# A change to a kernel

A Trainium2 kernel in raw Bass. Each change is traced through the code before it is run; then its result is given, and at the end why.

## The inputs

From the reference program:

~~~python
D_MODEL = 1024
BATCH = 1
SEQ = 128
DEPTH = 2
DEC_BATCH = 1
DEC_SEQ = 256
PAST_LEN = 128
GRID_W = 64
HEAD_DIM = 64
ATTN_HEADS = 8
ATTN_KV_HEADS = 2
ATTN_GROUP = ATTN_HEADS // ATTN_KV_HEADS
DIFF_HEADS = 4
DIFF_QK_DIM = 2 * HEAD_DIM
DIFF_V_DIM = 2 * HEAD_DIM
RWKV_HEADS = 8
RWKV_HEAD_DIM = 64
BRANCH_WIDTH = 512
W_LORA = 64
A_LORA = 64
G_LORA = 128
D_FF = 2816
Q_BLOCK = 128
N_BRANCH = 3
N_MOD = 9
ROPE_THETA = 10000.0
ROPE_AXIS_DIM = HEAD_DIM // 2
DEEPNORM_ALPHA = (2.0 * DEPTH) ** 0.25
DEEPNORM_BETA = (8.0 * DEPTH) ** -0.25
LN_EPS = 1e-5
RMS_EPS = 1e-6
RWKV_GN_EPS = 64e-5
A_Q_W = ATTN_HEADS * HEAD_DIM
A_KV_W = ATTN_KV_HEADS * HEAD_DIM
B_QK_W = DIFF_HEADS * DIFF_QK_DIM
B_V_W = DIFF_HEADS * DIFF_V_DIM
C_IN_W = 3 * BRANCH_WIDTH + 2 * W_LORA + 2 * A_LORA + G_LORA
IN_SPLITS = (N_BRANCH * D_MODEL, A_Q_W, A_KV_W, A_KV_W, B_QK_W, B_QK_W, B_V_W, C_IN_W)
IN_WIDTH = sum(IN_SPLITS)
kernel_name = 'hybrid_flow_prefix_trunk'
~~~

The reference program's inputs, by name, type and shape:

~~~text
x_prompt: float32 [1, 128, 1024]
x_sample: float32 [1, 256, 1024]
cache_attn_k: float32 [1, 2, 2, 128, 64]
cache_attn_v: float32 [1, 2, 2, 128, 64]
cache_diff_k: float32 [1, 2, 4, 128, 128]
cache_diff_v: float32 [1, 2, 4, 128, 128]
state_rwkv: float32 [1, 2, 2, 8, 64, 64]
c: float32 [1, 1024]
c_ctx: float32 [1024]
w_mod: float32 [2, 1024, 9216]
b_mod: float32 [2, 9216]
ln_g: float32 [2, 3, 1024]
ln_b: float32 [2, 3, 1024]
ffn_w_in: float32 [2, 2, 1024, 5632]
ffn_w_out: float32 [2, 2, 2816, 1024]
w_in: float32 [2, 1024, 7296]
qk_norm_g: float32 [2, 2, 64]
diff_lambda: float32 [2, 4, 64]
diff_subln_g: float32 [2, 128]
rwkv_mu: float32 [2, 1920]
rwkv_w0: float32 [2, 2, 512]
rwkv_w2: float32 [2, 2, 64, 512]
rwkv_a0: float32 [2, 2, 512]
rwkv_a2: float32 [2, 2, 64, 512]
rwkv_g2: float32 [2, 128, 512]
rwkv_k_k: float32 [2, 512]
rwkv_k_a: float32 [2, 512]
rwkv_r_k: float32 [2, 8, 64]
rwkv_gn_g: float32 [2, 512]
rwkv_gn_b: float32 [2, 512]
w_up: float32 [2, 3, 512, 1024]
w_out: float32 [2, 1024, 1024]
~~~

## The kernel

This version passes the check below. Parts that the changes do not touch are left out, as marked.

~~~python
import math
from contextlib import ExitStack
import numpy as np
import concourse.bass as bass
from concourse import mybir
ALU = mybir.AluOpType
ACT = mybir.ActivationFunctionType
AX_X = mybir.AxisListType.X
F32 = mybir.dt.float32
F32R = mybir.dt.float32r
D = 1024
KD = D // 128
# ... lines 13 to 15 left out
TOK = TP + TS
NCH = TOK // 128
# ... lines 18 to 25 left out
NB = BW // 128
# ... lines 27 to 33 left out
C_BLOCKS = 15
# ... lines 35 to 37 left out
CH = 64
NQ = TOK // CH
# ... lines 40 to 45 left out
ACC = 4
RAW, SPL, LOOK = 3, 4, 2
# ... lines 48 to 51 left out
LATE_Q = 15
CO_ID, CO_ONE, CO_BLK, CO_ROT, CO_SWAP = 0, 128, 256, 384, 512
# ... lines 54 to 116 left out
def plan_layer():
# ... lines 118 to 131 left out
    def up(br, mp):
        chunks.append(("u", br, mp))
        groups.append(("u", br, 2 * mp))
        groups.append(("u", br, 2 * mp + 1))
# ... lines 136 to 145 left out
    for unit in plan_fillers():
# ... lines 147 to 154 left out
        for mp in range(KD // 2):
# ... lines 156 to 161 left out
    chunk_no = {k: n for n, k in enumerate(chunks)}
# ... lines 163 to 167 left out
def plan_attention():
    units, set_turn, turn_unit = [], {}, []
# ... lines 170 to 183 left out
def mod_schedule():
    quads = N_MOD * KD // 4
    units = 2 * quads
    first, late = 8, 6
    steps = 2 * NF
    inner = units - first - late
    after = [first + -(-inner * (i + 1) // steps) for i in range(steps)]
# ... lines 191 to 193 left out
def build(nc, I, O):
    chunk_no, group_no, group_end = plan_layer()
    units, set_turn, turn_unit = plan_attention()
    chunk_list = list(chunk_no)
    NCHUNK = len(chunk_list)
    NQUAD, mod_first, mod_after = mod_schedule()
    fillers = plan_fillers()
# ... lines 201 to 205 left out
    with glob:
        def sb(name, shape, dt=F32, ctx=glob):
            return ctx.enter_context(nc.sbuf_tensor(name, shape, dt))
# ... lines 209 to 220 left out
        lt = sb("lt", [128, 2 * NQ, CH])
        with ExitStack() as same:
            raw = sb("raw", [128, RAW, 1024], ctx=same)
# ... lines 224 to 240 stand in the diff
        lam = sb("lam", [128, 12 + 2 * NQ])
        eps, half = lam[:, 8:12], lam[:, 12:12 + 2 * NQ].rearrange("p (d q) -> p d q", d=2)
        small = sb("small", [128, 16])
        half_bias = sb("half_bias", [128, 16])
        ln_st = sb("ln_st", [128, 24])
        ln_a = sb("ln_a", [128, 2, 2, KD])
        shift_c, delta_c, rstd_c = ln_st[:, 0:3], ln_st[:, 3:6], ln_st[:, 6:9]
# ... lines 248 to 251 left out
        heads2 = cst[:, CO_BLK:CO_BLK + 128].rearrange("p (h d) -> p h d", h=2)[:, :, 0]
# ... lines 253 to 264 left out
        with ExitStack() as mix:
            cmix = sb("cmix", [128, C_BLOCKS, TOK], ctx=mix)
            merged = sb("merged", [128, KD, TOK], ctx=mix)
            with ExitStack() as ph:
# ... lines 269 to 273 left out
                gate1 = sb("gate1", [128, KD, TOK], ctx=ph)
                br_hi = sb("br_hi", [128, NB, TOK], F32R, ph)
                br_lo = sb("br_lo", [128, NB, TOK], F32R, ph)
                gu = sb("gu", [128, 2, TOK], ctx=ph)
# ... lines 278 to 292 left out
            with ExitStack() as ph:
# ... lines 294 to 304 left out
                guc = sb("guc", [128, 2, TOK], ctx=ph)
                tl = sb("tl", [128, 2 * NQ, CH], ctx=ph)
                kk = sb("kk", [128, TOK], ctx=ph)
                osum = sb("osum", [128, TOK], ctx=ph)
                ksum = sb("ksum", [128, 2, TOK], ctx=ph)
                sg = sb("sg", [128, 2, TOK], ctx=ph)
                aa = sb("aa", [128, 2, TOK], ctx=ph)
                cs = sb("cs", [128, 2, TOK], ctx=ph)
# ... lines 313 to 324 stand in the diff
        pb = [glob.enter_context(nc.psum_tensor(f"pb{i}", [128, 512], F32)) for i in range(4)]
        raw_in = [sem(f"raw_in{i}") for i in range(RAW)]
        hi_done, lo_done, chunk_used = sem("hi_done"), sem("lo_done"), sem("chunk_used")
        acc_free = [sem(f"acc_free{i}") for i in range(ACC)]
# ... lines 329 to 340 left out
        pads, cin_ready, csum_ready, cmix_ready = (sem(n) for n in ("pads", "cin_ready", "csum_ready", "cmix_ready"))
        qsq_ready, qn_ready = sem("qsq_ready"), sem("qn_ready")
        rms_sums, rms_std, rms_inv, rms_spread = (sem(n) for n in ("rms_sums", "rms_std", "rms_inv", "rms_spread"))
        rot_done, rope_ready, swap_done, swap_ready = (sem(n) for n in ("rot_done", "rope_ready", "swap_done", "swap_ready"))
        cache_in, kt_done, kc_ready = (sem(n) for n in ("cache_in", "kt_done", "kc_ready"))
        vt_done, kout_t, kout_ready, kv_out = (sem(n) for n in ("vt_done", "kout_t", "kout_ready", "kv_out"))
        scored, max_done, exp_done, probs_ready = (sem(n) for n in ("scored", "max_done", "exp_done", "probs_ready"))
        probs_t, probs_t_ready, weighted_done = (sem(n) for n in ("probs_t", "probs_t_ready", "weighted_done"))
        tile_read, branch_hi, branch_ready = (sem(n) for n in ("tile_read", "branch_hi", "branch_ready"))
        sub_sq, sub_done = sem("sub_sq"), sem("sub_done")
        sig_done, gated, merged_done, merged_hi = (sem(n) for n in ("sig_done", "gated", "merged_done", "merged_hi"))
        lora_in, lora_act, vtok_t, vtok_ready = (sem(n) for n in ("lora_in", "lora_act", "vtok_t", "vtok_ready"))
        kk_sq, kk_ms, kk_std, rn_ready, rn_t, kk_ready = (
            sem(n) for n in ("kk_sq", "kk_ms", "kk_std", "rn_ready", "rn_t", "kk_ready"))
        lora_decay, decay_done, lora_rate, rate_done, sg_ready = (
            sem(n) for n in ("lora_decay", "decay_done", "lora_rate", "rate_done", "sg_ready"))
# ... lines 357 to 376 left out
            def done(ins, s):
                count[s.name] = count.get(s.name, 0) + 1
                ins.then_inc(s, 1)
                eng.wait_ge(s, count[s.name])
# ... lines 381 to 388 left out
        def wait_group(eng, key):
            eng.wait_ge(chunk_used, group_end[key] + 1)
        def free_sem(key):
            return acc_free[group_no[key] % ACC]
        def wait_freed(eng, key):
            eng.wait_ge(free_sem(key), group_no[key] // ACC + 1)
# ... lines 395 to 482 left out
        def pre_high(act, done, i, inside):
            act.wait_ge(raw_in[i], 16 * ((len(range(PRE + i, NCHUNK, RAW)) if inside else 0) + 1))
            if inside:
                act.wait_ge(chunk_used, NCHUNK)
# ... lines 487 to 552 left out
        with nc.Fori(0, DEPTH, hint_back_edge=True) as l:
# ... lines 554 to 559 left out
            def chunk_src(key):
# ... lines 561 to 571 left out
                if kind == "u":
                    _, br, mp = key
# ... lines 574 to 581 left out
            with nc.Block() as block:
                @block.sync
                def _(sy):
# ... lines 585 to 592 left out
                    def load_chunk(key):
                        n = chunk_no[key]
                        src, nk, nc_ = chunk_src(key)
                        if n < PRE:
                            return
                        if n >= RAW + PRE:
                            sy.wait_ge(lo_done, n - RAW + 1 - PRE)
                        sy.dma_start(raw[:, n % RAW, 0:nk * nc_].rearrange("p (k c) -> p k c", k=nk), src
                                     ).then_inc(raw_in[n % RAW], 16)
# ... lines 602 to 626 left out
                    stores = chunk_no[("g", 0, KD - 2)]
                    for n in range(mid + LOOK + 4, stores):
                        load_chunk(chunk_list[n])
                    for n in range(NB + 1):
                        wait_freed(sy, ("vt", n))
                    sy.dma_start(O["new_attn_v_l"][bass.ds(l, 1)].rearrange("l h p d -> p (l h) d"),
                                 va[:, 0, :].rearrange("p (h d) -> p h d", h=2)).then_inc(kv_out, 16)
                    sy.dma_start(O["new_diff_v_l"][bass.ds(l, 1)].rearrange("l h p d -> p (l h) d"),
                                 vb[:, 0, :].rearrange("p (h d) -> p h d", h=4)).then_inc(kv_out, 16)
                    sy.wait_ge(kout_ready, 2)
                    sy.dma_start(O["new_attn_k_l"][bass.ds(l, 1)].rearrange("l h p d -> p (l h) d"),
# ... lines 638 to 664 stand in the diff
                    for p in range(2 * MODR):
                        pre_load(sy, following, p, True)
                        load_chunk(chunk_list[late + p])
                    for n in range(late + 2 * MODR, NCHUNK):
                        load_chunk(chunk_list[n])
# ... lines 670 to 675 left out
                    sy.wait_ge(y_done, NCH)
                    sy.wait_ge(y_rest, NCH)
# ... lines 678 to 681 left out
                def _(pe):
                    def open_group(key):
                        g = group_no[key]
                        if g >= ACC:
                            pe.wait_ge(acc_free[g % ACC], g // ACC)
                    def open_chunk(key):
                        if chunk_no[key] >= PRE:
                            pe.wait_ge(lo_done, chunk_no[key] + 1 - PRE)
# ... lines 690 to 698 left out
                    def project(key, base=None, step=None, half=None):
# ... lines 700 to 709 left out
                        mm.then_inc(chunk_used, 1)
                    def project_first(keys, base):
# ... lines 712 to 714 left out
                        for k in range(KD):
                            pe.wait_ge(xm_ready, KD * base + k + 1)
                            for key in keys:
                                mm = mm3(gbank(key)[:, 0:TOK], weights(key, k * 128), xm_tile(k), k == 0, k == KD - 1)
                                if k == KD - 1:
                                    mm.then_inc(chunk_used, 1)
# ... lines 721 to 727 left out
                    def mod_unit(n):
                        Q, r, i = n // 2, n % 2, n - 2 * PRE_Q
                        late = Q >= LATE_Q
# ... lines 731 to 774 left out
                    def ffn(f):
# ... lines 776 to 785 left out
                        for m in range(KD):
                            open_group(("o", f, m))
                            for c in range(3):
# ... lines 789 to 795 left out
                                mm.then_inc(chunk_used, 1)
# ... lines 797 to 808 left out
                    def up(br, mp, hi, lo, half=None):
# ... lines 810 to 819 left out
                        mm.then_inc(chunk_used, 1)
# ... lines 821 to 850 left out
                    def expand(bank, by, col):
                        for c in range(NCH):
                            for hh in range(2):
                                mm = pe.matmul(bank[HALVES[hh], c * 128:(c + 1) * 128],
                                               by[:, c, col + hh:col + hh + 1].to_broadcast([128, CH]), ident, start=True, stop=True)
                        return mm
                    pe.wait_ge(lam_dot, 1)
                    pe.wait_ge(rms_inv, 1)
                    for i in range(5):
                        if i >= 1:
                            pe.wait_ge(qn_ready, i)
                        expand(pb[1], rq[:, i, :, :], 0).then_inc(rms_spread, 1)
# ... lines 863 to 885 left out
                    def scores(un):
# ... lines 887 to 889 left out
                        for n, e in un["sets"]:
                            if n >= 2:
                                pe.wait_ge(exp_done, n - 1)
# ... lines 893 to 906 left out
                    def turn(un, i=0):
                        u, t, slot = un["u"], un["turns"][i], un["sets"][i if un["tile"] < NB else 1][0] % 4
                        pe.wait_ge(probs_ready, t + 1)
                        if t >= 1:
                            pe.wait_ge(probs_t_ready, t)
                        if u >= 2 and units[u - 2]["last"] and units[u - 2]["tile"] >= NB:
                            pe.wait_ge(sub_done, units[u - 2]["tile"] - NB + 1)
                        for k in range(1 if un["c"] == 0 else 3):
                            mm = pe.transpose(pb[2][:, k * 128:(k + 1) * 128], pr[:, slot, k * 128:(k + 1) * 128], ident)
                        mm.then_inc(probs_t, 1)
                    def weigh(un):
# ... lines 918 to 922 left out
                        if un["first"] and tile > NB:
                            pe.wait_ge(rms_std, 1 + tile - NB)
                        elif un["first"] and tile >= 1:
                            pe.wait_ge(branch_ready, tile)
# ... lines 927 to 936 left out
                        mm.then_inc(weighted_done, 1)
                    def sub_sums(un):
                        pe.wait_ge(sub_sq, un["tile"] - NB + 1)
                        token_sums(0, t1, True).then_inc(rms_sums, 1)
                    def sub_spread_out(un):
                        pe.wait_ge(rms_inv, 1 + un["tile"] - NB + 1)
                        pe.wait_ge(probs_t_ready, min(un["turns"][0] + 2, len(turn_unit)))
                        spread(pb[2], rsub).then_inc(rms_spread, 1)
                    def filler(key, half):
# ... lines 946 to 950 left out
                        elif key[0] == "u":
                            if key[2] == 0:
                                pe.wait_ge(branch_ready, NB)
# ... lines 954 to 956 left out
                    for u, un in enumerate(units):
# ... lines 958 to 970 left out
                        if u >= 2 and units[u - 2]["last"] and units[u - 2]["tile"] >= NB:
                            sub_spread_out(units[u - 2])
                        if u >= 1:
                            weigh(units[u - 1])
                    def quads(out, lhs, rhs, start, stop):
                        for hp in HALVES:
                            mm = pe.matmul(out[hp], lhs[hp], rhs[hp], start=start, stop=stop, skip_group_check=True)
                        return mm
                    def turn_vtok(j):
# ... lines 980 to 1021 stand in the diff
                                pe.wait_ge(decay_done, 2 * j + 1)
                            elif j >= 3:
                                pe.wait_ge(out_done, j - 2)
                        pe.matmul(bank[:, 0:TOK], lora_w[HALVES[d], j * 128:(j + 1) * 128], cmix[HALVES[d], 12, :],
                                  start=True, stop=True).then_inc(lora_decay, 1)
# ... lines 1027 to 1033 stand in the diff
                        d, n, bank = p // 3, 6 * j + p, pb[(p + 2) % 4]
                        if p % 3 == 0:
                            pe.wait_ge(ab_ready, 2 * j + d + 1)
# ... lines 1037 to 1043 stand in the diff
                            pe.wait_ge(xt_ready, 2 * (NL + 1) * j - 3 + p)
                        for e in range(2):
                            q = (2 * p + e) % NQ
                            for i in range(2):
                                at = e * 4 * CH + i * 2 * CH
                                mm = quads(bank[:, at:at + 2 * CH], (bt, kt)[i][:, d, q * CH:(q + 1) * CH],
# ... lines 1050 to 1089 left out
                    def start_states(j):
                        pe.wait_ge(state_in, 32)
                        if j + 1 < NB:
                            pe.wait_ge(kk_ready, j + 2)
# ... lines 1094 to 1153 left out
                    def tile_sums(j):
                        pe.wait_ge(o_read, j + 1)
                        pe.matmul(acc[2][:, 0:TOK], blk, osum[:, :], start=True, stop=True).then_inc(gn_mean, 1)
                        pe.wait_ge(bonus_in, j + 1)
                        pe.wait_ge(snew_ready, j + 1)
                        pe.matmul(acc[3][:, 0:TOK], blk, guc[:, 0, :], start=True, stop=True).then_inc(bonus_sum, 1)
                    def tile_var(j):
                        pe.wait_ge(gn_taken, 3 * j + 1)
                        for c in range(NCH):
                            mm = pe.matmul(acc[2][:, 2 * c:2 * c + 2], guc[:, 1, c * 128:(c + 1) * 128], heads2, start=True, stop=True)
                        mm.then_inc(gn_var, 1)
                    def tile_root(j):
                        pe.wait_ge(gnr_ready, j + 1)
                        expand(acc[2], gnr, 0).then_inc(gnr_t, 1)
                    def tile_gate(j):
# ... lines 1169 to 1191 stand in the diff
                            prepare_decay(j + 1, 1)
                        gram(j, 2)
                        if old:
                            scan_update(s, 0)
                        turn_tok(j, 0, 0)
                        gram(j, 3)
# ... lines 1198 to 1281 left out
                def _(act):
                    link, done, freed = linker(act, ach)
                    nsplit = [PRE]
                    def splits_to(n):
                        for c in range(nsplit[0], min(n + 1, NCHUNK)):
                            act.wait_ge(raw_in[c % RAW], 16 * ((c - PRE) // RAW + 1))
                            if c >= SPL:
                                act.wait_ge(chunk_used, c - SPL + 1)
# ... lines 1290 to 1292 left out
                    def ahead(key):
                        splits_to(chunk_no[key] + LOOK)
# ... lines 1295 to 1359 left out
                    for i in range(C_BLOCKS):
# ... lines 1361 to 1363 left out
                        if i >= 3:
                            act.wait_ge(cmix_ready, i - 2)
                        link(act.activation(cin[:, i % 3, 1:1 + TP], gbank(key)[:, 0:TP], ACT.Copy))
                        freed(act.activation(cin[:, i % 3, 3 + TP:3 + TOK], gbank(key)[:, TP:TOK], ACT.Copy), key)
                    def take(key):
                        wait_group(act, key)
                        bank = gbank(key)[:, 0:TOK]
                        if key[0] == "g":
                            if key[1] == 2:
                                act.wait_ge(kv_out, 64)
                            gate = (merged, gate1, gate2)[key[1]]
                            freed(act.activation(gate[:, key[2], :], bank, ACT.Tanh, scale=0.5), key)
                        else:
                            freed(act.activation(qk[:, qk_keys.index(key), :], bank, ACT.Copy), key)
# ... lines 1378 to 1392 left out
                    act.wait_ge(cmix_ready, C_BLOCKS)
                    done(act.activation(cmix[:, 12, :], cmix[:, 12, :], ACT.Tanh), lora_act)
                    done(act.activation(cmix[:, 14, :], cmix[:, 14, :], ACT.Sigmoid), lora_act)
                    def copy_turned(un, i=0):
                        t, w = un["turns"][i], 128 if un["c"] == 0 else TOK
                        act.wait_ge(probs_t, t + 1)
                        if t >= 3:
                            act.wait_ge(weighted_done, turn_unit[t - 3] + 1)
                        done(act.activation(pT[:, t % 3, :, :].rearrange("p k t -> p (k t)")[:, 0:w], pb[2][:, 0:w], ACT.Copy
                                       ), probs_t_ready)
                    def exps(un):
                        w = 128 if un["c"] == 0 else TOK
                        for n, _ in un["sets"]:
                            act.wait_ge(max_done, n + 1)
                            if n >= 4:
                                act.wait_ge(probs_t, set_turn[n - 4] + 1)
                            done(act.activation(pr[:, n % 4, 0:w], pb[n % 2][:, 0:w], ACT.Exp, scale=SCALE,
                                           bias=st[:, n % 4, 1:2], accum_out=st[:, n % 4, 2:3]), exp_done)
                    def finish_a(un):
                        act.wait_ge(weighted_done, un["u"] + 1)
                        done(act.activation(br_hi[:, un["tile"], :], pb[3][:, 0:TOK], ACT.Copy), branch_hi)
                    def sub_square(un):
                        act.wait_ge(tile_read, un["tile"] - NB + 1)
                        done(act.activation(t1[:, :], t2[:, :], ACT.Square), sub_sq)
                    def sub_root(un):
                        act.wait_ge(rms_sums, 5 + un["tile"] - NB + 1)
                        done(act.activation(rsub[:, :], pb[3][:, 0:NCH], ACT.Sqrt, scale=1.0 / 128, bias=eps[:, 1:2]), rms_std)
                    def sub_high(un):
                        k = un["tile"] - NB
                        if k == 0:
                            act.wait_ge(chunk_used, chunk_no[("u", 0, KD // 2 - 1)] + 1)
                        act.wait_ge(sub_done, k + 1)
                        done(act.activation(br_hi[:, k, :], t2[:, :], ACT.Copy), branch_hi)
                    for u, un in enumerate(units):
# ... lines 1427 to 1432 left out
                        for key in fillers[u]:
                            if key[0] not in ("rot", "vt"):
                                ahead(key)
                        if 1 <= u <= NB * NCH:
                            copy_turned(units[u - 1], 1)
                        for key in fillers[u]:
                            if key[0] == "g":
                                take(key)
                        if sub:
                            sub_high(units[u - 2])
# ... lines 1443 to 1465 stand in the diff
                        j, d = g // 2, g % 2
# ... lines 1467 to 1473 stand in the diff
                        j, d = g // 2, g % 2
                        done(act.activation(kt[:, d, :], aa[:, d, :], ACT.Identity, scale=small[:, 12 + j:13 + j],
                                            bias=small[:, 8 + j:9 + j]), key_part)
                    def prepare_square(j):
# ... lines 1478 to 1484 stand in the diff
                        act.wait_ge(z_ready, g + 1)
                        link(act.activation((cs, sg)[d][:, d, :], zi[:, d, :], ACT.Exp, scale=-KAPPA))
                    def exp_writes(g):
                        d = g % 2
                        mine = (sg, cs)[d][:, d, :]
                        link(act.activation(mine, mine, ACT.Exp, scale=-KAPPA))
                    def exp_keys(g):
                        d = g % 2
                        link(act.activation(zi[:, d, :], zi[:, d, :], ACT.Exp, scale=KAPPA))
# ... lines 1494 to 1496 left out
                    def gram(j, p):
                        n, bank = 6 * j + p, pb[(p + 2) % 4]
                        if j >= 1 and p == 0:
                            act.wait_ge(ltm_ready, 2 * NL * j)
                        act.wait_ge(gram_done, n + 1)
                        done(act.activation(lt[:, 2 * p:2 * p + 2, :],
                                            bank[:, :].rearrange("p (u c) -> p u c", u=2)[:, :, 0:CH], ACT.Copy), lt_ready)
# ... lines 1504 to 1524 left out
                    def tile_square(j):
                        act.wait_ge(gn_moved, 2 * j + 1)
                        done(act.activation(guc[:, 1, :], osum[:, :], ACT.Square), gn_taken)
                    def tile_std(j):
                        act.wait_ge(gn_var, j + 1)
                        done(act.activation(gnr[:, :, :].rearrange("p c h -> p (c h)"), acc[2][:, 0:2 * NCH], ACT.Sqrt, scale=1.0 / HD,
                                            bias=eps[:, 2:3]), gn_taken)
                    def tile_affine(j):
                        act.wait_ge(gn_moved, 2 * j + 2)
                        done(act.activation(osum[:, :], osum[:, :], ACT.Identity, scale=par[:, 163 + j:164 + j],
                                            bias=par[:, 167 + j:168 + j]), gn_taken)
# ... lines 1536 to 1568 stand in the diff
                        copy_tok(j, 0, 0)
                        gram(j, 3)
                        if old:
                            scan_right(s, 1)
                        gram(j, 4)
                        copy_tok(j, 0, 1)
                        gram(j, 5)
# ... lines 1576 to 1651 left out
                def _(pool):
# ... lines 1653 to 1698 left out
                    for i in range(C_BLOCKS):
                        wait_freed(pool, ("c", i))
                        if i >= 2:
                            pool.wait_ge(cmix_ready, i - 1)
# ... lines 1703 to 1721 left out
                    def keys(g):
                        j, d = g // 2, g % 2
                        pool.wait_ge(key_raw, g + 1)
                        pool.wait_ge(kk_ready, j + 1)
# ... lines 1726 to 1741 left out
                    for j in range(NB):
                        nxt, old = j + 1 < NB, j >= 1
# ... lines 1744 to 1764 left out
                def _(dve):
# ... lines 1766 to 1774 left out
                    def ahead(key):
                        splits_to(chunk_no[key] + LOOK)
# ... lines 1777 to 1891 left out
                    dve.wait_ge(cmix_ready, C_BLOCKS)
                    take_values(0)
                    dve.wait_ge(rms_std, 1)
# ... lines 1895 to 1941 left out
                    def normalise(un):
                        w = 128 if un["c"] == 0 else TOK
                        for n, e in un["sets"]:
                            s, p = n % 4, pr[:, n % 4, 0:w]
                            dve.wait_ge(exp_done, n + 1)
# ... lines 1947 to 1961 left out
                    def sub_read(un):
                        dve.wait_ge(weighted_done, un["u"] + 1)
                        done(dve.tensor_copy(t2[:, :], pb[3][:, 0:TOK]), tile_read)
                    def sub_norm(un):
                        k = un["tile"] - NB + 1
                        dve.wait_ge(rms_std, 1 + k)
                        done(dve.reciprocal(rsub[:, :], rsub[:, :]), rms_inv)
                    def sub_scale(un):
                        k = un["tile"] - NB + 1
                        dve.wait_ge(rms_spread, 5 + k)
                        done(dve.scalar_tensor_tensor(out=t2[:, :], in0=t2[:, :], scalar=small[:, 4:5], in1=pb[2][:, 0:TOK],
                                                 op0=ALU.mult, op1=ALU.mult), sub_done)
                    def sub_low(un):
                        k = un["tile"] - NB
                        dve.wait_ge(branch_hi, NB + k + 1)
                        done(dve.tensor_tensor(br_lo[:, k, :], t2[:, :], br_hi[:, k, :].bitcast(F32), ALU.subtract), branch_ready)
                    def gate_up(br, m, gate, scratch):
# ... lines 1979 to 1989 left out
                    for u, un in enumerate(units):
# ... lines 1991 to 1998 left out
                        for key in fillers[u]:
# ... lines 2000 to 2005 left out
                            elif key[0] == "u":
                                for e in range(2):
                                    gate_up(0, 2 * key[2] + e, None, None)
                        if sub:
                            sub_scale(units[u - 2])
                            sub_low(units[u - 2])
# ... lines 2012 to 2045 stand in the diff
                        dve.wait_ge(sg_ready, g + 1)
                        link(dve.tensor_tensor_scan(cs[:, d, :], cst[:, CO_RST:CO_RST + TOK], sg[:, d, :], 0.0, ALU.mult, ALU.add))
                    def centre_sums(g):
                        d = g % 2
                        link(dve.tensor_scalar(half[:, d, :], chunked(cs[:, d, :])[:, :, CH - 1], 0.5, None, ALU.mult))
                        mid = half[:, d, :].rearrange("p (q o) -> p q o", o=1).to_broadcast([128, NQ, CH])
                        if d == 0:
                            link(dve.tensor_tensor(chunked(zi[:, d, :]), chunked(cs[:, d, :]), mid, ALU.subtract))
                            done(dve.tensor_tensor(sg[:, d, :], zi[:, d, :], sg[:, d, :], ALU.subtract), z_ready)
                        else:
                            link(dve.tensor_tensor(chunked(cs[:, d, :]), mid, chunked(cs[:, d, :]), ALU.subtract))
                            done(dve.tensor_tensor(zi[:, d, :], cs[:, d, :], sg[:, d, :], ALU.add), z_ready)
# ... lines 2058 to 2061 left out
                    def prepare_queries(g):
                        j, d = g // 2, g % 2
                        reads, writes = ((cs, sg), (sg, cs))[d]
                        dve.wait_ge(exps_done, g + 1)
                        link(dve.tensor_tensor(gg[:, j % 2, d, 0:NQ - 1], eh[:, j % 2, d, 0:NQ - 1], eh[:, j % 2, d, 1:NQ], ALU.mult))
                        link(dve.scalar_tensor_tensor(out=ar[:, j % 2, d, :, 0, :], in0=chunked(kk[:, :]), scalar=-1.0,
                                                      in1=chunked(writes[:, d, :]), op0=ALU.mult, op1=ALU.mult))
                        link(dve.tensor_tensor(ar[:, j % 2, d, :, 1, :], cmix[:, j, :].rearrange("p (q t) -> p q t", q=NQ),
                                               chunked(reads[:, d, :]), ALU.mult))
# ... lines 2071 to 2075 left out
                    def gram(j, p):
                        d, n, bank = p // 3, 6 * j + p, pb[(p + 2) % 4]
                        dve.wait_ge(lt_ready, n + 1)
                        src = bank[:, :].rearrange("p (u c) -> p u c", u=2)[:, :, CH:4 * CH]
                        o = CO_MASK + 3 * CH * d
                        done(dve.tensor_tensor(grs[j % 2][:, 2 * p:2 * p + 2, :, :].rearrange("p u a t -> p u (a t)"), src,
                                               over(cst[:, o:o + 3 * CH], 2), ALU.mult), gram_read)
# ... lines 2083 to 2131 left out
                    def tile_root(j):
                        dve.wait_ge(gn_taken, 3 * j + 2)
                        done(dve.reciprocal(gnr[:, :, :], gnr[:, :, :]), gnr_ready)
                    def tile_norm(j):
                        dve.wait_ge(gnr_t, j + 1)
                        done(dve.tensor_tensor(osum[:, :], osum[:, :], acc[2][:, 0:TOK], ALU.mult), gn_moved)
                    def tile_out(j):
                        dve.wait_ge(gn_taken, 3 * j + 3)
# ... lines 2140 to 2155 stand in the diff
                        gram(j, 0)
                        gram(j, 1)
                        if old:
                            scan_solve(s, 0)
                        gram(j, 2)
# ... lines 2161 to 2280 left out
~~~

## The check

Each version is built for the chip and then run in the instruction-level simulator with its race detector on. The run must end, and the outputs must be finite and agree with the reference within bounds. A version can fail by a data race, a semaphore race, a deadlock, NaN or inf, wrong values, a read of memory that it has not written, or a refusal by the build. The simulator fills memory that was never written with NaN and refuses most reads of bytes that still belong to an earlier tile.

## Change 1, to the kernel above

~~~diff
--- before.py
+++ after.py
@@ -224,17 +224,21 @@
         gr2 = sb("gr2", [128, 2 * NQ, 3, CH])
         xt2 = sb("xt2", [128, 2 * NQ, CH])
         spare, ended = (chunk_no[("u", 2, 0)] + LOOK) % SPL, chunk_no[("u", 1, KD // 2 - 1)] % SPL
-        assert (ended, spare) == (0, SPL - 1)
+        assert (ended, spare) == (0, SPL - 1) and chunk_no[("u", 1, 1)] % SPL == 2
         with ExitStack() as same:
             w_hi = sb("w_hi", [128, SPL, 1024], F32R, same)
         btok2 = sb("btok2", [128, 2 * NQ, CH])
-        sb("w_hi_kept", [128, (SPL - 1) * 1024 - 2 * NQ * CH])
-        bt, rs = sb("bt", [128, 2, TOK]), sb("rs", [128, 4, CH])
+        sb("w_hi_kept", [128, 2 * 1024 - 2 * NQ * CH])
+        bt = sb("bt", [128, 2, TOK])
+        sb("w_hi_kept2", [128, 2 * 1024 - 2 * TOK - 4 * CH])
+        rs = sb("rs", [128, 4, CH])
         with ExitStack() as same:
             w_lo = sb("w_lo", [128, SPL, 1024], F32R, same)
         ktok2 = sb("ktok2", [128, 2 * NQ, CH])
-        sb("w_lo_kept", [128, (SPL - 1) * 1024 - 2 * NQ * CH])
-        kt, sas = sb("kt", [128, 2, TOK]), sb("sas", [128, 4, CH])
+        sb("w_lo_kept", [128, 2 * 1024 - 2 * NQ * CH])
+        kt = sb("kt", [128, 2, TOK])
+        sb("w_lo_kept2", [128, 2 * 1024 - 2 * TOK - 4 * CH])
+        sas = sb("sas", [128, 4, CH])
         par = sb("par", [128, 176])
         modv = sb("modv", [128, N_MOD, KD, 2])
         condW = sb("condW", [128, KD, 62])
@@ -313,12 +317,13 @@
                 zi = sb("zi", [128, 2, TOK], ctx=ph)
                 eh = sb("eh", [128, 2, 2, NQ], ctx=ph)
                 gg = sb("gg", [128, 2, 2, NQ], ctx=ph)
-                rn = sb("rn", [128, NCH, 2 * NB], ctx=ph)
                 gnr = sb("gnr", [128, NCH, 2], ctx=ph)
                 sp = sb("sp", [128, 4, CH], ctx=ph)
                 spo = sb("spo", [128, 2, CH], ctx=ph)
                 sld = sb("sld", [128, 2, NB, CH], ctx=ph)
-                ksq = (cs[:, 0, :], cs[:, 1, :], zi[:, 0, :], zi[:, 1, :])
+                ksq = (guc[:, 0, :], guc[:, 1, :], tl[:, 0:NQ, :].rearrange("p q s -> p (q s)"),
+                       tl[:, NQ:2 * NQ, :].rearrange("p q s -> p (q s)"))
+                rn = ln_st[:, :].rearrange("p (c h) -> p c h", c=NCH)
         brc_hi, brc_lo = xm_hi[:, 0:NB, :], xm_hi[:, NB:2 * NB, :]
         grs, xts, btoks, ktoks = (gr2, gr), (xt2, xt), (btok2, btok), (ktok2, ktok)
         acc = [glob.enter_context(nc.psum_tensor(f"acc{i}", [128, 512], F32)) for i in range(ACC)]
@@ -638,27 +643,29 @@
                                  kst[:, 0, :].rearrange("p (h d) -> p h d", h=2)).then_inc(kv_out, 16)
                     sy.dma_start(O["new_diff_k_l"][bass.ds(l, 1)].rearrange("l h p d -> p (l h) d"),
                                  kst[:, 1:5, :]).then_inc(kv_out, 16)
-                    rwk = chunk_no[("u", 2, 0)]
-                    for n in range(stores, rwk + LOOK):
+                    up1, rwk = chunk_no[("u", 1, 0)], chunk_no[("u", 2, 0)]
+                    for n in range(stores, up1):
                         load_chunk(chunk_list[n])
                     sy.wait_ge(scored, len(set_turn))
                     sy.dma_start(lora_w[:, :], lay("rwkv_w2").rearrange("l s r c -> (l s r) c")).then_inc(lora_in, 16)
                     sy.dma_start(lora_a[:, :], lay("rwkv_a2").rearrange("l s r c -> (l s r) c")).then_inc(lora_in, 16)
                     sy.dma_start(lora_g[:, :], lay("rwkv_g2").rearrange("l r c -> (l r) c")).then_inc(lora_in, 16)
+                    for n in range(up1, rwk + 1):
+                        load_chunk(chunk_list[n])
                     sy.wait_ge(branch_ready, 2 * NB)
                     sy.wait_ge(kv_out, 64)
                     for d in range(2):
                         sy.dma_start(sld[:, d, :, :],
                                      lay("state_rwkv_l")[:, d].rearrange("l (j h) v k -> (l h v) j k", h=2)).then_inc(state_in, 16)
                     sy.wait_ge(o_done, NB - 1)
-                    for n in range(rwk + LOOK, rwk + 2 * RAW - 1):
+                    for n in range(rwk + 1, rwk + 1 + RAW):
                         load_chunk(chunk_list[n])
                     sy.wait_ge(snew_ready, NB)
                     for d in range(2):
                         sy.dma_start(O["new_state_l"][bass.ds(l, 1), d].rearrange("l (j h) v k -> (l h v) j k", h=2),
                                      sld[:, d, :, :]).then_inc(st_out, 16)
                     late = chunk_no[("o", 1, 1, 0)]
-                    for n in range(rwk + 2 * RAW - 1, late):
+                    for n in range(rwk + 1 + RAW, late):
                         load_chunk(chunk_list[n])
                     wait_group(sy, ("b", 1, NF - 1))
                     pre_rows(sy, following)
@@ -980,42 +987,21 @@
                         for q in range(NQ):
                             mm = quads(pb[j][:, q * CH:(q + 1) * CH], cmix[:, 8 + j, q * CH:(q + 1) * CH], id64, True, True)
                         mm.then_inc(vtok_t, 1)
-                    turn(units[-1])
-                    filler(fillers[len(units)][0], None)
-                    weigh(units[-1])
-                    pe.wait_ge(cmix_ready, C_BLOCKS)
-                    pe.wait_ge(exp_done, len(set_turn))
-                    turn_vtok(0)
-                    turn_vtok(1)
-                    filler(fillers[len(units) + 1][0], None)
-                    sub_sums(units[-1])
-                    filler(fillers[len(units) + 2][0], None)
-                    sub_spread_out(units[-1])
-                    pe.wait_ge(rms_std, 1 + NB)
-                    turn_vtok(3)
-                    pe.wait_ge(sub_done, NB)
-                    turn_vtok(2)
-                    pe.wait_ge(branch_ready, 2 * NB)
-                    up(1, 0, br_hi, br_lo)
-                    up(1, 1, br_hi, br_lo)
-                    pe.wait_ge(vtok_ready, NB)
-                    for j in range(NB):
-                        pe.wait_ge(kk_sq, j + 1)
-                        for c in range(NCH):
-                            mm = pe.matmul(pb[0][:, 2 * NB * c + 2 * j:2 * NB * c + 2 * j + 2], ksq[j][:, c * 128:(c + 1) * 128],
-                                           heads2, start=True, stop=True)
-                    mm.then_inc(kk_ms, 1)
-                    up(1, 2, br_hi, br_lo)
-                    pe.wait_ge(lora_in, 48)
-                    pe.wait_ge(lora_act, 2)
+                    def key_sums():
+                        for j in range(NB):
+                            pe.wait_ge(kk_sq, j + 1)
+                            for c in range(NCH):
+                                mm = pe.matmul(pb[2][:, 2 * NB * c + 2 * j:2 * NB * c + 2 * j + 2], ksq[j][:, c * 128:(c + 1) * 128],
+                                               heads2, start=True, stop=True)
+                        mm.then_inc(kk_ms, 1)
                     def prepare_norm(j):
                         pe.wait_ge(rn_ready, 1)
                         if j >= 1:
                             pe.wait_ge(rate_done, 2 * j + 1)
-                        expand(acc[1] if j >= 1 else pb[1], rn, 2 * j).then_inc(rn_t, 1)
+                        expand(acc[1] if j >= 1 else pb[3], rn, 2 * j).then_inc(rn_t, 1)
                     def prepare_decay(j, d):
                         if j == 0:
-                            bank = pb[2 + d]
+                            bank = pb[d]
                         else:
                             bank = acc[3]
                             if d == 1:
@@ -1027,7 +1013,7 @@
                     def prepare_rate(j, d):
                         if j == 0:
                             pe.wait_ge(decay_done, d + 1)
-                        bank = pb[2 + d] if j == 0 else acc[1 - d]
+                        bank = pb[d] if j == 0 else acc[1 - d]
                         pe.matmul(bank[:, 0:TOK], lora_a[HALVES[d], j * 128:(j + 1) * 128], cmix[HALVES[d], 13, :],
                                   start=True, stop=True).then_inc(lora_rate, 1)
                     def gram(j, p):
@@ -1037,7 +1023,7 @@
                         if p >= 4:
                             pe.wait_ge(gram_read, n - 3)
                         elif j == 0:
-                            pe.wait_ge((rate_done, rate_done, kk_std, kk_ready)[p], (1, 2, 1, 1)[p])
+                            pe.wait_ge(vtok_ready, NB)
                         elif p < 2:
                             pe.wait_ge(xi_ready, 2 * NL * j - 1 + p)
                         else:
@@ -1169,23 +1155,48 @@
                         pe.wait_ge(bonus_read, j + 1)
                         pe.matmul(acc[3][:, 0:TOK], lora_g[:, j * 128:(j + 1) * 128], cmix[:, 14, :], start=True, stop=True
                                   ).then_inc(out_gate, 1)
-                    prepare_norm(0)
+                    tail = [unit[0] for unit in fillers[len(units):]]
+                    turn(units[-1])
+                    filler(tail[0], None)
+                    weigh(units[-1])
+                    pe.wait_ge(lora_in, 48)
+                    pe.wait_ge(lora_act, 2)
+                    pe.wait_ge(exp_done, len(set_turn))
                     prepare_decay(0, 0)
                     prepare_decay(0, 1)
-                    up(1, 3, br_hi, br_lo)
+                    key_sums()
+                    filler(tail[1], None)
+                    sub_sums(units[-1])
                     prepare_rate(0, 0)
                     prepare_rate(0, 1)
-                    for m in range(KD - ACC, KD):
-                        wait_freed(pe, ("u", 1, m))
+                    filler(tail[2], None)
+                    pe.wait_ge(kk_std, 1)
+                    sub_spread_out(units[-1])
+                    pe.wait_ge(rms_std, 1 + NB)
+                    prepare_norm(0)
+                    pe.wait_ge(rate_done, 2)
+                    turn_vtok(0)
+                    turn_vtok(1)
+                    pe.wait_ge(branch_ready, 2 * NB)
+                    up(1, 0, br_hi, br_lo)
+                    turn_vtok(2)
+                    pe.wait_ge(kk_ready, 1)
+                    turn_vtok(3)
+                    for mp in range(1, KD // 2):
+                        up(1, mp, br_hi, br_lo)
                     for j in range(NB):
                         nxt, old = j + 1 < NB, j >= 1
                         s = j - 1
                         gram(j, 0)
                         if old:
                             scan_right(s, 0)
-                        if nxt:
+                            if nxt:
+                                prepare_decay(j + 1, 0)
+                        gram(j, 1)
+                        if not old:
+                            for m in range(KD - ACC, KD):
+                                wait_freed(pe, ("u", 1, m))
                             prepare_decay(j + 1, 0)
-                        gram(j, 1)
                         if old:
                             scan_solve(s, 0)
                         if nxt:
@@ -1443,23 +1454,12 @@
                         if u >= 1 and units[u - 1]["last"]:
                             (finish_a if un["tile"] <= NB and units[u - 1]["tile"] < NB else sub_square)(units[u - 1])
                     copy_turned(units[-1])
-                    ahead(fillers[len(units)][0])
-                    take(fillers[len(units)][0])
-                    sub_square(units[-1])
-                    ahead(fillers[len(units) + 1][0])
-                    take(fillers[len(units) + 1][0])
-                    sub_root(units[-1])
-                    ahead(fillers[len(units) + 2][0])
-                    take(fillers[len(units) + 2][0])
-                    sub_high(units[-1])
-                    ahead(("u", 1, 0))
-                    ahead(("u", 1, 1))
                     def prepare_decay(g):
                         j, d = g // 2, g % 2
                         act.wait_ge(lora_decay, g + 1)
                         if g >= 2:
                             act.wait_ge(ab_ready, g - 1)
-                        bank = acc[3] if j >= 1 else pb[2 + d]
+                        bank = acc[3] if j >= 1 else pb[d]
                         done(act.activation(sg[:, d, :], bank[:, 0:TOK], ACT.Tanh, scale=0.5, bias=half_bias[:, 4 * d + j:4 * d + j + 1]
                                        ), decay_done)
                     def prepare_rate(g):
@@ -1467,7 +1467,7 @@
                         act.wait_ge(lora_rate, g + 1)
                         if g >= 2:
                             act.wait_ge(ab_ready, g - 1)
-                        bank = acc[1 - d] if j >= 1 else pb[2 + d]
+                        bank = acc[1 - d] if j >= 1 else pb[d]
                         done(act.activation(aa[:, d, :], bank[:, 0:TOK], ACT.Tanh, scale=0.5,
                                             bias=half_bias[:, 8 + 4 * d + j:9 + 4 * d + j]), rate_done)
                     def key_factor(g):
@@ -1478,7 +1478,7 @@
                         done(act.activation(ksq[j], cmix[:, 4 + j, :], ACT.Square, scale=par[:, 151 + j:152 + j]), kk_sq)
                     def prepare_roots():
                         act.wait_ge(kk_ms, 1)
-                        done(act.activation(rn[:, :, :].rearrange("p c h -> p (c h)"), pb[0][:, 0:2 * NB * NCH], ACT.Sqrt,
+                        done(act.activation(rn[:, :, :].rearrange("p c h -> p (c h)"), pb[2][:, 0:2 * NB * NCH], ACT.Sqrt,
                                             bias=eps[:, 3:4]), kk_std)
                     def exp_reads(g):
                         d = g % 2
@@ -1536,33 +1536,46 @@
                     def tile_high(j):
                         act.wait_ge(out_done, j + 1)
                         done(act.activation(brc_hi[:, j, :], osum[:, :], ACT.Copy), brc_hi_s)
-                    act.wait_ge(branch_ready, 2 * NB)
-                    act.wait_ge(kv_out, 64)
+                    tail = [unit[0] for unit in fillers[len(units):]]
+                    ahead(tail[0])
                     for j in range(NB):
                         prepare_square(j)
-                    ahead(("u", 1, 2))
-                    prepare_roots()
-                    ahead(("u", 1, 3))
+                    take(tail[0])
+                    act.wait_ge(weighted_done, len(units))
                     for g in range(2):
                         prepare_decay(g)
+                    sub_square(units[-1])
+                    ahead(tail[1])
+                    take(tail[1])
+                    prepare_roots()
+                    sub_root(units[-1])
+                    ahead(tail[2])
                     for g in range(2):
                         prepare_rate(g)
+                    take(tail[2])
+                    sub_high(units[-1])
+                    act.wait_ge(branch_ready, 2 * NB)
                     for g in range(2):
-                        key_factor(g)
-                    for g in range(2):
+                        ahead(("u", 1, g))
                         exp_reads(g)
                         exp_writes(g)
                         exp_keys(g)
                         exp_halves(g)
+                    act.wait_ge(chunk_used, chunk_no[("u", 1, 1)] + 1)
+                    for g in range(2):
+                        key_factor(g)
+                    ahead(("u", 1, 2))
                     for j in range(NB):
                         nxt, old = j + 1 < NB, j >= 1
                         s, g0, g1 = j - 1, 2 * j + 2, 2 * j + 3
                         gram(j, 0)
                         if old:
                             scan_right(s, 0)
-                        if nxt:
+                            if nxt:
+                                prepare_decay(g0)
+                        gram(j, 1)
+                        if not old:
                             prepare_decay(g0)
-                        gram(j, 1)
                         if nxt:
                             prepare_decay(g1)
                         gram(j, 2)
@@ -2012,34 +2025,22 @@
                         if u >= 1 and units[u - 1]["last"]:
                             (finish_a if units[u - 1]["tile"] < NB else sub_read)(units[u - 1])
                     def take_vtok(j):
-                        dve.wait_ge(vtok_t, (1, 2, 4, 3)[j])
+                        dve.wait_ge(vtok_t, j + 1)
                         done(dve.tensor_copy(vtok[:, j, :, :].rearrange("p q v -> p (q v)"), pb[j][:, 0:TOK]), vtok_ready)
-                    ahead(fillers[len(units)][0])
-                    sub_read(units[-1])
-                    take_vtok(0)
-                    take_vtok(1)
-                    ahead(fillers[len(units) + 1][0])
-                    sub_norm(units[-1])
-                    ahead(fillers[len(units) + 2][0])
-                    sub_scale(units[-1])
-                    take_vtok(3)
-                    sub_low(units[-1])
-                    take_vtok(2)
                     def gate_pair(mp):
-                        ahead(("u", 1, mp))
+                        if mp < 3:
+                            ahead(("u", 1, mp))
                         for e in range(2):
-                            gate_up(1, 2 * mp + e, gate1, gu[:, e, :])
-                    gate_pair(0)
-                    gate_pair(1)
-                    dve.wait_ge(kk_std, 1)
-                    done(dve.reciprocal(rn[:, :, :], rn[:, :, :]), rn_ready)
-                    gate_pair(2)
+                            gate_up(1, 2 * mp + e, gate1, gu[:, e, :] if mp < 3 else (osum[:, :], ksum[:, 1, :])[e])
+                    def key_roots():
+                        dve.wait_ge(kk_std, 1)
+                        done(dve.reciprocal(rn[:, :, :], rn[:, :, :]), rn_ready)
                     def chunked(t):
                         return t.rearrange("p (q t) -> p q t", q=NQ)
                     def prepare_norm(j):
                         dve.wait_ge(rn_t, j + 1)
                         done(dve.scalar_tensor_tensor(out=kk[:, :], in0=cmix[:, 4 + j, :], scalar=par[:, 151 + j:152 + j],
-                                                      in1=(acc[1] if j >= 1 else pb[1])[:, 0:TOK], op0=ALU.mult, op1=ALU.mult
+                                                      in1=(acc[1] if j >= 1 else pb[3])[:, 0:TOK], op0=ALU.mult, op1=ALU.mult
                                                       ), kk_ready)
                     def sum_decays(g):
                         d = g % 2
@@ -2140,16 +2141,34 @@
                         link(dve.tensor_tensor(osum[:, :], osum[:, :], guc[:, 0, :], ALU.add))
                         dve.wait_ge(out_gate, j + 1)
                         done(dve.tensor_tensor(osum[:, :], osum[:, :], acc[3][:, 0:TOK], ALU.mult), out_done)
+                    tail = [unit[0] for unit in fillers[len(units):]]
+                    ahead(tail[0])
+                    sub_read(units[-1])
+                    ahead(tail[1])
+                    key_roots()
+                    sub_norm(units[-1])
+                    ahead(tail[2])
+                    sum_decays(0)
+                    sub_scale(units[-1])
                     prepare_norm(0)
-                    gate_pair(3)
-                    for g in range(2):
-                        sum_decays(g)
-                        centre_sums(g)
+                    sub_low(units[-1])
+                    centre_sums(0)
+                    take_vtok(0)
+                    take_vtok(1)
+                    sum_decays(1)
+                    centre_sums(1)
+                    gate_pair(0)
+                    take_vtok(2)
+                    take_vtok(3)
+                    gate_pair(1)
                     for g in range(2):
                         prepare_keys(g)
+                    prepare_queries(0)
+                    gate_pair(2)
+                    prepare_queries(1)
                     for g in range(2):
-                        prepare_queries(g)
                         prepare_decayed(g)
+                    gate_pair(3)
                     for j in range(NB):
                         nxt, old = j + 1 < NB, j >= 1
                         s, g0, g1 = j - 1, 2 * j + 2, 2 * j + 3
~~~

### Trace

1. Hunks in order.
 - Overlay of `w_hi`/`w_lo`: `bt`, `kt` move to column 2048; `rs`, `sas` stay at the end; the assertion grows.
 - `rn` becomes a view of `ln_st`; `ksq` moves from `cs`/`zi` to `guc`/`tl`.
 - Sync: lora loads go before chunk `("u",1,0)`; prefetch stops at `rwk`; ranges shift.
 - PE: `key_sums` uses `pb[2]`, norm(0) `pb[3]`, decay/rate(0) `pb[d]`; gram(0) waits `vtok_ready`; the tail is reordered; decay(1,0) follows gram(0,1).
 - Act: banks and tail reordered; `branch_ready` and `kv_out` waits move or go.
 - DVE: tail reordered, `vtok_t` thresholds `j + 1`, last gate pair's scratch is `osum`/`ksum[:, 1]`.

2. Overlay sizes. The three 128-column transposes and `w = ... TOK` give TOK = 384, so NQ = 6 and NCH = 3. `btok2` takes 0..768, the pad 1280, `bt` 2048..2816, the second pad 2048-768-256 = 1024, and `rs` 3840..4096. This is the old 4096 total, so nothing later shifts. `bt`/`kt` lie in slot 2, `rs`/`sas` in slot 3.

3. Can a weight split overwrite `bt`, or `bt` overwrite live weights? The assertions put u10, u11, u12, u13, u20 in slots 1, 2, 3, 0, 1. The last early split is `ahead(("u", 1, 2))`, which reaches u12+2 = u20, slot 1 (1024..2048, over pad only). `if mp < 3` keeps DVE from splitting u21 into slot 2. Act writes `kt` only after `act.wait_ge(chunk_used, chunk_no[("u", 1, 1)] + 1)`. DVE reaches `prepare_keys` after `gate_pair(1)`, whose groups come from u11. `btok2` in slot 0 follows u13, as the old assertion intends. The overlap is closed on the printed lines.

4. Raw ring, RAW = 3. Loading chunk n waits for the low split of n-3. Before the loop sync loads through u20, needing u11's split, done at `ahead(tail[2])`. After `o_done >= 3` it loads rwk+1..rwk+3; the highest needs rwk, split in `gate_pair(2)`. These are again three chunks. rwk+4 needs u21's split and comes after the state stores are issued. The later split code is left out, but `splits_to` continues from its own counter, so an unsplit u21 is picked up.

5. Does moving the lora loads deadlock? Sync waits `scored`, which all comes before the last turn. Chunks up to up1-1 precede the lora loads; up1-1 needs the split of up1-4, already done. `ahead(tail[0])` needs only tail chunks. `ahead(tail[1])` needs up1, loaded after lora without waiting for PE's `lora_in`. No cycle there.

6. Tail across the engines. Act squares first, so `kk_sq` is available to `key_sums`. PE weighs; DVE reads `pb[3]`; Act squares `t1`; PE does tail[1] and `sub_sums`. Act takes tail[1], makes roots, then `sub_root`. DVE's `key_roots` then `sub_norm` match that order. PE's `kk_std`, `rms_inv`, `rn_ready` and `rate_done` waits all have producers that precede anything dependent on PE's next work. DVE's `sum_decays(0)` needs `sg_ready` 1; its Pool producer is left out and unchanged. Act's decay for it comes before `sub_square`, so the printed side feeds it early.

7. Later tail: `sub_low` needs `sub_high`, which follows take(tail[2]); then `branch_ready` reaches 8 and releases Act's exps and PE's `up(1,0)`. DVE centres g=0, takes vtok 0 and 1, centres g=1, so `z_ready` is 2 before `gate_pair(0)`. `ahead(("u",1,0))` in Act precedes its first exp. `up(1,2)` needs accumulators freed by `gate_pair(0)`; `up(1,3)` those of `gate_pair(1)`. Both engines split u13 by then. Every link advances.

8. PSUM banks. The Trainium skill's PSUM page says two engines on one bank and quadrant collide, so each handover needs a wait.
 - `pb[0]`, `pb[1]`: `exp_done` full closes the scores; `decay_done d+1` then `rate_done 2` close decay and rate; vtok 0 and 1 follow.
 - `pb[2]`: the last transpose is copied out before `weigh` can use it (that wait is left out); `key_sums`, then `kk_std 1`, then the spread, then `branch_ready 8` after `sub_scale`, then vtok 2.
 - `pb[3]`: `sub_sq` after `tile_read`; `rms_std 1+NB` after the root; `kk_ready 1` before vtok 3.
 - Gram(0): `vtok_ready 4` covers all four.
 Each is ordered.

9. Removed `pe.wait_ge(cmix_ready, C_BLOCKS)`: does PE read `cmix` unordered? PE waits `lora_act, 2`, and Act incremented that only after `act.wait_ge(cmix_ready, C_BLOCKS)`. The order carries through. vtok 0..3 are issued and counted in order, so `j + 1` is right.

10. `rn` in `ln_st`: 3 x 8 = 24 columns, exactly the buffer. Act writes all 24 through the Sqrt, DVE inverts, PE expands. Printed uses of `ln_st` are LN statistics; nothing printed uses it inside the mix phase.

11. `osum` and `ksum[:, 1]` as scratch at `gate_pair(3)`: `osum` is first needed for tile sums in the loop, which DVE enters afterwards. `ksum` writers are left out; were they per direction, Pool could meet the scratch, were they per tile parity they could not. The printed lines do not settle this.

12. Phase overlays. `prepare_square` now writes `guc`/`tl` before `branch_ready`, and `prepare_decay` writes `sg` after `weighted_done, len(units)`. `cs[:, 0]` and `kk` are written before `sub_low`; `zi` and `cs[:, 1]` after. Whether these share bytes with `t2`, `br_hi` or `gu` depends on left-out allocations. The order separates writes before and after each last reader, and no printed line shows a clash. Dropping `kv_out` on Act is covered where a `("g",2,*)` key is taken, which waits 64.

13. Loop start: PE does gram(0,0), gram(0,1), frees of the u1 accumulators, decay(1,0) in `acc[3]`; Act does gram 0, gram 1, decay. They match. Act's `ab_ready 1` comes from `prepare_decayed(0)` before `gate_pair(3)`. For j >= 1 both put the decay after `scan_right`.

14. Weighing: no certain fault is met. The riskiest access is the early writing of second-phase buffers over the attention phase (steps 11 and 12), where allocations are hidden. The riskiest visible one, `kt` in slot 2, is closed by the `chunk_used` wait. The forecast is a pass, with a data race as the remaining danger.

Verdict before the run: it passes the check (chance of passing: 69 in 100).

### Result

The version passed the check. It also gave the right result on a Trainium2 chip.

## Why change 1 passed

A near version deadlocked:

~~~text
DeadlockException: Deadlock detected!
simulate(): machine quiescent with 8 timeline(s) still parked — deadlock:
  Core 0: SP waits for DVE, DVE waits for ACT, ACT waits for PE, PE waits for SP.
  The program has branches, so an instruction said to be still to come may never run.
  Core 0: SP is stuck at I-17765 (FusedRegOps, just before kernel.py:605): lo_done (Sem104) is 126 and must be >= 127. DVE I-14479 (TensorTensor, kernel.py:1783) adds 1 on each pass of its loop, and DVE is stuck in that loop at I-16028; 212 more instructions would add to it.
[cut]
~~~

From that version to this one:

~~~diff
--- before.py
+++ after.py
@@ -644,6 +644,6 @@
                     sy.dma_start(O["new_diff_k_l"][bass.ds(l, 1)].rearrange("l h p d -> p (l h) d"),
                                  kst[:, 1:5, :]).then_inc(kv_out, 16)
-                    rwk = chunk_no[("u", 2, 0)]
-                    for n in range(stores, rwk + 1):
+                    up1, rwk = chunk_no[("u", 1, 0)], chunk_no[("u", 2, 0)]
+                    for n in range(stores, up1):
                         load_chunk(chunk_list[n])
                     sy.wait_ge(scored, len(set_turn))
@@ -651,4 +651,6 @@
                     sy.dma_start(lora_a[:, :], lay("rwkv_a2").rearrange("l s r c -> (l s r) c")).then_inc(lora_in, 16)
                     sy.dma_start(lora_g[:, :], lay("rwkv_g2").rearrange("l r c -> (l r) c")).then_inc(lora_in, 16)
+                    for n in range(up1, rwk + 1):
+                        load_chunk(chunk_list[n])
                     sy.wait_ge(branch_ready, 2 * NB)
                     sy.wait_ge(kv_out, 64)
~~~

The near version broke at the load order on the sync queue. PE now runs `pe.wait_ge(lora_in, 48)` before `prepare_decay(0, 0)`, ahead of `key_sums` and tail[1]. The passing version issues only `range(stores, up1)` first, then the three lora loads, then `range(up1, rwk + 1)`.

The near version put `range(stores, rwk + 1)` first. `load_chunk` waits `lo_done` for chunk n - RAW, so u13 waits for u10's low split and u20 for u11's. DVE makes those only in `ahead(tail[1])` and `ahead(tail[2])`. Act reaches its own `ahead(tail[1])` after `prepare_decay(g)`, whose `lora_decay` PE raises only after `lora_in` 48.

The message prints that ring: SP for DVE, DVE for ACT, ACT for PE, PE for SP, with `lo_done` at 126 needing 127. DVE is likely parked at `ahead(tail[1])`, on Act's high split, or at `key_roots`; SP at u13 or u20. The cut message does not say which.

With the lora loads ahead of u10, sync needs no later split before feeding PE. The rule comes from the code: sync issues in order, so a wait in an earlier load holds back every later one. Act's `chunk_used` wait on u11 keeps `kt` off live weights; removing it was not run.

The trace in hindsight. The forecast was right. Step 5 decided it: it put the lora loads before u10, checked that up1-1 needs only the split of up1-4, and found no cycle. It did not trace the reverse order that the near version deadlocked on.



Steps 4 to 7, like the account above, took the tail keys to be the three chunks just before u10, a plan that is left out. Steps 6, 11, 12 and 13 also lean on left-out Pool code, allocations or the writer of `ab_ready`. The pass settles the open doubts about `ksum` scratch and the phase overlays for the simulator; the chip run gave the right result.

To carry over. When a wait for a DMA moves earlier on a consuming engine, check every wait that the issuing queue makes before that DMA, and whether the engines that satisfy it already depend on the consumer.
